# A change to a kernel

A Trainium2 kernel in raw Bass. Each change is traced through the code before it is run; then its result is given, and at the end why.

## The inputs

From the reference program:

~~~python
D_MODEL = 1024
BATCH = 1
SEQ = 1024
DEPTH = 1
D_MIX = D_MODEL
SSM_WIDTH = D_MIX // 2
SSM_GROUP = 16
SSM_GROUPS = SSM_WIDTH // SSM_GROUP
SSM_STATE = 64
MLA_HEADS = 4
QK_NOPE = 128
QK_ROPE = 64
QK_DIM = QK_NOPE + QK_ROPE
V_HEAD = 128
MLA_WIDTH = MLA_HEADS * V_HEAD
Q_LORA = 256
KV_LORA = 128
PLE_DIM = 256
ROPE_THETA = 10000.0
Q_BLOCK = 128
LN_EPS = 1e-5
RMS_EPS = 1e-6
DT_MIN = 1e-3
DT_MAX = 1e-1
MAX_POS_OFFSET = 4096
DEEPNORM_ALPHA = (2 * DEPTH) ** 0.25
DEEPNORM_BETA = (8 * DEPTH) ** -0.25
IN_SPLITS = (SSM_WIDTH, SSM_WIDTH, Q_LORA, KV_LORA, QK_ROPE, MLA_WIDTH)
D_IN = sum(IN_SPLITS)
IN_SPLIT_POINTS = tuple(int(v) for v in np.cumsum(IN_SPLITS)[:-1])
GRID_W = 64
HEAD_DIM = 64
N_HEADS_DIL = 8
N_HEADS_NA = 8
WIDTH_DIL = N_HEADS_DIL * HEAD_DIM
WIDTH_NA = N_HEADS_NA * HEAD_DIM
DIL_PATTERNS = ((128, 1), (512, 4), (2048, 16))
QUERY_BLOCK = 64
NA_ROWS_MAX = 8
NA_COLS = 16
T5_BUCKETS = 32
T5_MAX_DISTANCE = 1024
D_FF = 2816
CONV_WIDTH = 3
def setup_inputs(seed=0):
    out = dict(first_inputs(seed))
    for name, value in second_inputs(seed + 1).items():
        if name != "x":
            out[name + "_2"] = value
    return out
def setup_inputs(seed=0):
    import zlib
    import numpy as np
    out = dict(_drawn_inputs(seed))
    spreads = {}
    factors = {'a_re': 64.0,
     'a_im': 64.0,
     'log_dt': 64.0,
     'b_re': 64.0,
     'b_im': 64.0,
     'c_re': 64.0,
     'c_im': 64.0,
     'b_glu': 8.0,
     'q_norm_g': 8.0,
     'kv_norm_g': 8.0,
     'g_mix_2': 8.0,
     'g_ffn_2': 3.758,
     'conv_b_2': 8.0,
     'g_final_2': 2.704}
    for name, (base, spread) in spreads.items():
        noise = np.random.default_rng([zlib.crc32(name.encode()), seed]).standard_normal(out[name].shape)
        drawn = base * np.exp(spread * noise) if base else spread * noise
        out[name] = __import__('jax').numpy.asarray(drawn.astype(out[name].dtype))
    for name, factor in factors.items():
        out[name] = (out[name] * factor).astype(out[name].dtype)
    return out
~~~

## The kernel

This version passes the check below. Parts that the changes do not touch are left out, as marked.

~~~python
import math
from contextlib import ExitStack
import numpy as np
import concourse.bass as bass
from concourse import mybir
F32 = mybir.dt.float32
I32 = mybir.dt.int32
F32R = mybir.dt.float32r
ALU = mybir.AluOpType
ACT = mybir.ActivationFunctionType
P = 128
SEQ = 1024
D = 1024
FT = D // P
BANK = 512
PAGE = 1024
# ... lines 17 to 20 left out
MASKED = -1e30
GROUPS, GC, STATE = 32, 16, 64
PAIRS = GROUPS // 2
STEP = P // GC
# ... lines 25 to 27 left out
HEADS2, HD = 8, 64
N_UP = 22
# ... lines 30 to 43 left out
def program(nc, t, out):
    with ExitStack() as ctx:
        sems = {}
        def S(name):
            if name not in sems:
                sems[name] = ctx.enter_context(nc.semaphore(name))
            return sems[name]
        front = ctx.enter_context(nc.sbuf_tensor("front", [P, FRONT * PAGE], F32))
        back = ctx.enter_context(nc.sbuf_tensor("back", [P, (PAGES - FRONT) * PAGE], F32))
        pages_at = nc.sbuf_base - PAGES * PAGE * 4
        def cols(a, b, parts=P):
            if b <= FRONT * PAGE:
                return front[0:parts, a:b]
            return back[0:parts, a - FRONT * PAGE:b - FRONT * PAGE]
# ... lines 58 to 60 left out
        ps = ctx.enter_context(nc.psum_tensor("ps", [P, 8, BANK], F32))
        def sb(name, cols, dt=F32):
            return ctx.enter_context(nc.sbuf_tensor(f"sb_{name}", [P, cols], dt))
        def page(a, n=1, off=0):
            return cols(a * PAGE + off, (a + n) * PAGE + off)
        def pages(a, n):
            return page(a, n).rearrange("p (k t) -> p k t", k=n)
        def two(b):
            return ps[:, b:b + 2, :].rearrange("p a b -> p (a b)")
        vec = sb("vec", N_VEC)
        ident = sb("ident", P)
# ... lines 72 to 118 left out
        PP, PT_IN = pages(28, FT), pages(36, 2)
        X2, X2_SUM = pages(42, FT), page(15)
        def sm(x):
# ... lines 122 to 131 stand in the diff
        _pt = 36 * PAGE
        NPT = [[cols(_pt + 768 * k + 384 * i, _pt + 768 * k + 384 * (i + 1)) for i in range(2)] for k in range(2)]
        NB = cols(38 * PAGE, 41 * PAGE).rearrange("p (b i v r c) -> p b i v r c", b=2, i=2, v=2, r=16)
        COLM = cols(41 * PAGE, 41 * PAGE + 24)
        VTR = pages(16, 4)
        MRG, GT = pages(20, FT), pages(38, 4)
        ACTV, UPB = pages(12, N_UP), pages(38, 4)
# ... lines 139 to 142 left out
        HH, HL = rounded_pages("h_high", 4, FT), rounded_pages("h_low", 42, FT)
        WR = rounded_pages("w_parts", 34, 4)
        AR = rounded_pages("ffn_parts", 38, 4)
        x_spill = nc.dram_tensor("residual", (D, SEQ), F32, kind="Internal").ap()\
# ... lines 147 to 153 stand in the diff
                view[:, bass.ds(m, 1), :].rearrange("p k t -> p (k t)")
        def one(view, m):
            return view[:, m:m + 1] if isinstance(m, int) else view[:, bass.ds(m, 1)]
# ... lines 157 to 173 left out
        def attention_pe(pe, A, bufs, items, per_turn, turns):
            SBUF, PTB = bufs
            n, step, used = len(items), 0, 0
            for what in steps_of(items, per_turn, turns):
                if what is not None:
                    if used >= 2:
                        pe.wait_ge(S(f"{A}_scores_read"), used - 1)
                    pair = two(2 * (used % 2))
                    used += 1
                if isinstance(what, str):
                    x = int(what)
                    pe.wait_ge(S(f"{A}_out_read"), (x + 1) * per_turn)
                    for k in range(8):
                        mm = pe.transpose(pair[:, k * P:(k + 1) * P], turns[x][0][:, k, :], ident[:])
                    mm.then_inc(S(f"{A}_scores"), 1)
                    continue
                i = step
                step += 1
                if i < n:
                    for c0, c1, lhsT, rhs, st, sp_ in items[i][0]:
                        mm = pe.matmul(pair[:, c0:c1], lhsT, rhs, start=st, stop=sp_)
                    mm.then_inc(S(f"{A}_scores"), 1)
                j = i - LAG
                if 0 <= j < n:
                    w = items[j][2]
                    pe.wait_ge(S(f"{A}_exp"), j + 1)
                    if j >= 1:
                        pe.wait_ge(S(f"{A}_pt_dve"), j)
                        if odd_copies(items, j - 1):
                            pe.wait_ge(S(f"{A}_pt_act"), odd_copies(items, j - 1))
                    for k in range(w // P):
                        mm = pe.transpose(two(4)[:, turned_at(k)],
                                          SBUF[j % NSB][:, k * P:(k + 1) * P], ident[:])
                    mm.then_inc(S(f"{A}_turned"), 1)
                j = i - LAG - 1
                if 0 <= j < n:
                    w, values, d = items[j][2:5]
                    pe.wait_ge(S(f"{A}_pt_dve"), j + 1)
                    if odd_copies(items, j):
                        pe.wait_ge(S(f"{A}_pt_act"), odd_copies(items, j))
                    if j >= 2:
                        pe.wait_ge(S(f"{A}_out_read"), j - 1)
                    for k in range(w // P):
                        mm = pe.matmul(ps[:, 6 + j % 2, 0:d], PTB[j % 2][:, turned_at(k)], values(k),
                                       start=k == 0, stop=k == w // P - 1)
                    mm.then_inc(S(f"{A}_out"), 1)
# ... lines 220 to 265 left out
        def attention_act(act, A, bufs, items, scale):
            SBUF, PTB = bufs
            n = len(items)
            for i in range(n + LAG):
                if i < n:
                    w = items[i][2]
                    act.wait_ge(S(f"{A}_negmax"), i + 1)
                    if i >= 4:
                        act.wait_ge(S(f"{A}_recip"), i - 3)
                    act.activation(SBUF[i % NSB][:, 0:w], SBUF[i % NSB][:, 0:w], ACT.Exp,
                                   bias=stat[:, 4 + i % 4:5 + i % 4], scale=scale,
                                   accum_out=stat[:, 8 + i % 4:9 + i % 4]).then_inc(S(f"{A}_exp"), 1)
                j = i - LAG
                if 0 <= j < n:
                    w = items[j][2]
                    if w > P:
                        h = w // P // 2 * P
                        act.wait_ge(S(f"{A}_turned"), j + 1)
                        if j >= 2:
                            act.wait_ge(S(f"{A}_out"), j - 1)
                        act.activation(PTB[j % 2][:, BANK:BANK + h], two(4)[:, BANK:BANK + h], ACT.Copy)\
                            .then_inc(S(f"{A}_pt_act"), 1)
        def scores_used(items, per_turn, turns, i):
            return [w for w in steps_of(items, per_turn, turns) if w is not None].index(i) + 1
        NSB = 3
        BUFS_1 = ([page(20), page(21), page(22)], [page(47), page(23)])
        BUFS_2 = ([page(32), page(33), page(34)], [page(35), page(36)])
        def mla_items():
            items = []
            for h in range(MLA_HEADS):
                for qb in range(8):
                    w = (qb + 1) * P
                    q = slice(qb * P, (qb + 1) * P)
                    sc = []
                    for c0 in range(0, w, BANK):
                        c1 = min(w, c0 + BANK)
                        sc.append((c0, c1, QN[:, h, q], KN[:, h, c0:c1], True, False))
                        sc.append((c0, c1, QR[:, h, q], KROT[:, c0:c1], False, True))
                    items.append((sc, CM[:, SEQ - w:SEQ], w,
                                  lambda k, h=h: VT[:, k, h * P:(h + 1) * P], P,
# ... lines 306 to 324 stand in the diff
            return hp, m, 8 * first, min(m + 2, 8) - first
        NA_UNITS, TURN_LAG, OUT_LAG = 32, 2, 3
        def by_tile(x):
            return x.rearrange("p (r m c) -> p m r c", m=8, c=8)
        def na_pe(pe):
            for u in range(NA_UNITS + OUT_LAG):
                if u < NA_UNITS:
                    hp, m, c0, n = na_unit(u)
                    if u >= 2:
                        pe.wait_ge(S("na_scores_read"), 2 * (u - 1))
                    for i in range(2):
                        h = slice(64 * i, 64 * i + 64)
                        keys = K2[h, hp, :].rearrange("p (r c) -> p r c", c=64)[:, :, c0:c0 + 8 * n]
# ... lines 338 to 341 left out
                if 0 <= t < NA_UNITS:
                    n = na_unit(t)[3]
                    pe.wait_ge(S("na_norm"), t + 1)
                    for i in range(2):
                        if t >= 1:
                            pe.wait_ge(S("na_pt_dve" if i else "na_pt_act"), t)
                        for j in range(n):
                            at = 384 * i + j * P
# ... lines 350 to 352 left out
                if 0 <= o < NA_UNITS:
                    hp, m, c0, n = na_unit(o)
# ... lines 355 to 441 left out
        def tiles_to(N, k):
            names = list(NORMS)
            return sum(NORMS[x] for x in names[:names.index(N)]) + k
# ... lines 445 to 461 left out
        def norm_pe(pe, N, kts, src, ones_, centered, T, ready=None, parts=FT):
# ... lines 463 to 493 left out
        def norm_act(act, N, kts, src, dst, gain, bias, epscol, centered, T, then=None):
# ... lines 495 to 507 left out
                act.wait_ge(S("norm_scaled"), tiles_to(N, k + 1))
# ... lines 509 to 517 left out
        def norm_dve(dve, N, kts, src, dst, centered, T):
# ... lines 519 to 526 left out
            dve.reciprocal(T[2][:, 256:512], T[2][:, 256:512]).then_inc(S("norm_rstd"), 1)
            dve.wait_ge(S("norm_spread"), norms_to(N))
            for k in range(kts):
                dve.tensor_tensor(quarters(dst(k)), quarters(src(k)), SPREAD, ALU.mult).then_inc(S("norm_scaled"), 1)
        TEMPS_1 = (page(24), page(25), page(26))
        TEMPS_2 = (page(44), page(45), page(46))
        TEMPS_3 = (page(12), page(13), page(14))
        BLOCKS_WIN = 32
# ... lines 535 to 553 stand in the diff
                sp.dma_start(ring[:, b % RING, 0:cols], src).then_inc(S(f"w_landed{b % RING}"), 16)
            def loads(base, first, srcs):
                for j, (src, cols) in enumerate(srcs):
                    if not (isinstance(first, int) and first + j < RING):
                        sp.wait_ge(S("w_used"), first + (j - RING + 1))
                    load(base + j, None, src, cols)
            def tile_of(w, m):
                return (w[bass.ds(m, 1)].rearrange("a p n -> (a p) n"), w.shape[2])
# ... lines 562 to 573 left out
            def with_ada(base, w, m0, ada0, its):
                with sp.Fori(0, its) as i:
                    blocks_ = []
                    for j in range(4):
                        blocks_ += [tile_of(w, i * 4 + (m0 + j)), tile_of(t["w_ada"], i * 4 + (ada0 + j))]
                    loads(base, i * 8 + base, blocks_)
            with_ada(B_WOUT, t["w_out"], 0, 16, 2)
# ... lines 581 to 596 stand in the diff
                            name, count = slot_free(b0 + per + j)
                            sp.wait_ge(S(name), i * more[name] + (count - more[name]))
                            load(b0 + j, None, src, cols)
# ... lines 600 to 608 stand in the diff
                .then_inc(S("colm_landed"), 16)
            for hp in range(4):
                if hp >= 2:
                    sp.wait_ge(S("na_scores_read"), 16 * (hp - 1))
                for i in range(2):
                    for r in range(16):
                        first = min(max(r - 4, 0), 8)
                        src = bass.AP(t["rpb"].tensor, (15 * (2 * hp + i) + r - first) * P + 48, [[1, 8], [P, 8], [1, 24]])
                        sp.dma_start(NB[8 * r:8 * r + 8, hp % 2, i, 0, 8 - first:16 - first, :], src)\
                            .then_inc(S(f"na_bias{hp % 2}"), 16)
# ... lines 619 to 630 left out
        def _(pool):
# ... lines 632 to 652 left out
            pool.dma_start(CM[:, SEQ - P:SEQ], t["causal"]).then_inc(S("cm_landed"), 16)
            pool.wait_ge(S("norm_ready"), tiles_to("q_norm", 2))
            for half in range(2):
                pool.dma_start(page(46)[64 * half:64 * half + 64, :], KR[0:64, :]).then_inc(S("kr_landed"), 16)
                pool.dma_start(page(47)[64 * half:64 * half + 64, :], KR[64:128, :]).then_inc(S("kr_landed"), 16)
# ... lines 658 to 667 stand in the diff
                pool.tensor_tensor(WR[n % 2], raw, zero[:, 0:1].to_broadcast((P, PAGE)), ALU.add)\
                    .then_inc(S("w_high"), 1)
                pool.wait_ge(S("w_high"), i * more + (n + 1))
# ... lines 671 to 677 stand in the diff
                if its > 1:
                    with pool.Fori(1, its) as i:
                        for j in range(per):
                            if kinds[j] == "split":
# ... lines 682 to 705 stand in the diff
            split_stage(B_QK2, 8, 2)
            na_pool(pool)
            pool.wait_ge(S("na_out"), NA_UNITS)
# ... lines 709 to 714 left out
        def _(act):
# ... lines 716 to 830 left out
            def high(k, ready, count, src):
                act.wait_ge(S(ready), count)
                act.activation(HH[k], src[:, k, :], ACT.Copy).then_inc(S("h_high"), 1)
            act.wait_ge(S("gains_made"), 1)
            act.wait_ge(S("norm_ready"), tiles_to("ln_1", FT))
            act.dma_start(x_spill, X2).then_inc(S("x2_spilled"), 16)
# ... lines 837 to 851 stand in the diff
                    if m < 4 and A == "na":
# ... lines 853 to 875 stand in the diff
                    .then_inc(S("na_v_act"), 1)
            qk_tiles("na", 10, B_QK2)
            na_act(act)
            def merge_body(i):
                for j in range(4):
                    for half in range(2):
                        act.wait_ge(S("gate_tile"), i * 8 + (2 * j + half + 1))
# ... lines 883 to 933 left out
        def _(dve):
# ... lines 935 to 1154 left out
            dve.sem_inc(S("gains_made"), 1)
            norm_dve(dve, "rms_mix", FT, lambda k: X2[:, k, :], lambda k: HV[:, k, :], False, TEMPS_3)
            def low(base, src):
                for k in range(FT):
                    dve.wait_ge(S("h_high"), base + k + 1)
                    dve.tensor_tensor(HL[k], src(k), HH[k].bitcast(F32), ALU.subtract)\
                        .then_inc(S("h_split"), 1)
# ... lines 1162 to 1176 stand in the diff
                    .then_inc(S("na_v_dve"), 1)
            for m in range(8):
                dve.wait_ge(S("na_v_turned"), m + 1)
                dve.tensor_copy(V2[:, m, :], ps[:, 5 + m % 2, :]).then_inc(S("na_v_ready"), 1)
            na_dve(dve)
            dve.wait_ge(S("ada_read"), 12)
            tt(ada[:, 32:48], ada_raw[:, 32:48], VV("b_ada")[:, 32:48], ALU.add)
            link(dve.scalar_tensor_tensor(gains[:, 8:16], ada[:, 32:40], 1.0, VV("g_ffn"), ALU.add, ALU.mult))
            dve.sem_inc(S("gains_made"), 1)
# ... lines 1186 to 1244 left out
        def _(pe):
# ... lines 1246 to 1332 left out
            pe.wait_ge(S("norm_scaled"), tiles_to("kv_norm", 1))
# ... lines 1334 to 1349 left out
            pe.sem_inc(S("w_used"), 1)
# ... lines 1351 to 1359 left out
            pe.sem_inc(S("w_used"), 1)
# ... lines 1361 to 1369 left out
            pe.sem_inc(S("w_used"), 1)
            pe.wait_ge(S("yg_ready"), 4)
            pe.wait_ge(S("qr_free"), 2)
            for m in range(4):
# ... lines 1374 to 1376 left out
                mm = tile(2 * (m % 2), (B_GLU + m // 2) % RING, lambda k: YF[:, k, :], kts=4,
                          at=(m % 2) * P, step=2 * P)
# ... lines 1379 to 1381 left out
                    pe.sem_inc(S("w_used"), 1)
# ... lines 1383 to 1387 left out
            for m in range(8):
# ... lines 1389 to 1391 left out
                mm = tile(2 * (m % 2), (B_PP + m // 4) % RING, lambda k: PT_IN[:, k, :], kts=2,
                          at=(m % 4) * P, step=BANK)
# ... lines 1394 to 1396 left out
                    pe.sem_inc(S("w_used"), 1)
# ... lines 1398 to 1404 left out
            pe.wait_ge(S("ada_read"), 8)
            norm_pe(pe, "ln_1", FT, lambda k: X2_SUM, ones[:], True, TEMPS_3,
                    lambda k: pe.wait_ge(S("tile_added"), FT - 1), 1)
            norm_pe(pe, "rms_mix", FT, None, ones[:], False, TEMPS_3)
            pe.wait_ge(S("norm_scaled"), tiles_to("rms_mix", FT))
# ... lines 1410 to 1418 stand in the diff
                        pe.wait_ge(S("h_split"), waits + k + 1)
                    for n, (w_, x_) in enumerate(((0, HH), (0, HL), (2, HH))):
                        for nt in range(2):
                            mm = pe.matmul(ps[:, bank + nt, :], WR[slot + w_][:, k * P:(k + 1) * P],
                                           x_[k][:, nt * BANK:(nt + 1) * BANK],
                                           start=k == 0 and n == 0, stop=k == FT - 1 and n == 2)
# ... lines 1425 to 1465 stand in the diff
                                    at = k * BANK + j * P
                                    mm = pe.matmul(ps[:, 2 * j + nt, :], WR[n % 2 + w_][:, at:at + P],
                                                   x_[2 * b + k][:, nt * BANK:(nt + 1) * BANK],
                                                   start=b == 0 and k == 0 and m == 0,
                                                   stop=b == 3 and k == 1 and m == 2)
# ... lines 1471 to 1508 stand in the diff
            na_pe(pe)
            pe.wait_ge(S("na_out_read"), 8)
            def turns_of(b, i, per):
                return i * (per // RING) + b // RING
            def merge_body(i):
                first = isinstance(i, int) and i == 0
# ... lines 1515 to 1532 left out
            pe.sem_inc(S("raw_used"), 1)
            pe.wait_ge(S("gate_free"), 16)
            pe.wait_ge(S("gate_used"), 8)
            def wo2_body(i):
                first = isinstance(i, int) and i == 0
# ... lines 1538 to 1543 left out
                    tile3(2 * (j % 2), n % 2, None if start else "w_used", FT if start else None)\
# ... lines 1545 to 1549 left out
            pe.sem_inc(S("w_used"), 1)
            sum_pe(pe, "rms_ffn", TEMPS_5)
            pe.wait_ge(S("norm_scaled"), tiles_to("rms_ffn", FT))
# ... lines 1553 to 1561 left out
                        tile3(4 * j + 2 * half, n % 2, None if start else "w_used", 2 * FT if start else None)\
# ... lines 1563 to 1567 left out
            pe.sem_inc(S("w_used"), 1)
# ... lines 1569 to 1595 left out
    def cols(v):
        return v.reshape(-1, P).T
# ... lines 1598 to 1612 left out
    p_ = _np.arange(P)
# ... lines 1614 to 1675 left out
~~~

## The check

Each version is built for the chip and then run in the instruction-level simulator with its race detector on. The run must end, and the outputs must be finite and agree with the reference within bounds. A version can fail by a data race, a semaphore race, a deadlock, NaN or inf, wrong values, a read of memory that it has not written, or a refusal by the build. The simulator fills memory that was never written with NaN and refuses most reads of bytes that still belong to an earlier tile.

## Change 1, to the kernel above

~~~diff
--- before.py
+++ after.py
@@ -122,10 +122,14 @@
             return small[:, x * PAIRS:(x + 1) * PAIRS]
         x_dram = nc.dram_tensor("ssm_in_by_feature", (512, SEQ), F32, kind="Internal").ap()
         y_dram = nc.dram_tensor("ssm_out_by_feature", (512, SEQ), F32, kind="Internal").ap()
-        Q2, K2 = pages(12, 8), pages(20, 4)
+        K2 = pages(20, 4)
         V2 = page(24, 4).rearrange("p (k d) -> p k d", k=8)
         OAT = pages(28, 4)
-        TB = [cols(37 * PAGE, 37 * PAGE + 1920), cols(39 * PAGE, 39 * PAGE + 1920)]
+        DQ, DK, DVT = pages(28, 4), pages(24, 4), pages(38, 4)
+        DV = cols(12 * PAGE, 12 * PAGE + 19 * BANK).rearrange("p (s d) -> p s d", s=19)
+        DTAB = [32 * PAGE, 12 * PAGE + 19 * BANK]
+        DSC = [page(34 + k) for k in range(3)]
+        DPT, DPC = 37 * PAGE, 38 * PAGE
         QN2, ONT = pages(12, 4), pages(16, 4)
         NSC = [cols(32 * PAGE + 768 * k, 32 * PAGE + 768 * (k + 1)) for k in range(2)]
         NP = [cols(32 * PAGE + 768 * k, 32 * PAGE + 768 * (k + 1)) for k in range(2, 5)]
@@ -147,7 +151,7 @@
             .rearrange("(k p) t -> p k t", p=P)
         relb, gains, zero = sb("relb", 8), sb("gains", 16), sb("zero", 1)
         na_min, na_sum, na_inv = sb("na_min", 8), sb("na_sum", 8), sb("na_inv", 8)
-        dist_dram = nc.dram_tensor("bias_by_distance", (HEADS2, 2048), F32, kind="Internal").ap()
+        dist_dram = nc.dram_tensor("bias_by_distance", (HEADS2, 1024), F32, kind="Internal").ap()
         conv = vec[:, VEC["conv_w"][0]:VEC["conv_w"][0] + 8 * N_UP]
         def pg(view, m):
             return view[:, m, :] if isinstance(m, int) else \
@@ -306,19 +310,127 @@
                                   OBUF[h % 2][:, qb, :]))
             turns = [(OBUF[h % 2], GM[:, h, :], GM[:, h, :]) for h in range(MLA_HEADS)]
             return items, 8, turns
-        def out_pages(second_out):
-            return [p_.rearrange("p (k d) -> p k d", k=8) for p_ in (page(41), second_out)]
-        def dil_items():
-            obuf = out_pages(page(12))
-            items = []
-            for h in range(HEADS2):
-                for qb in range(8):
-                    sc = [(c, c + BANK, Q2[:, h, qb * P:(qb + 1) * P], K2[:, h // 2, c:c + BANK], True, True)
-                          for c in (0, BANK)]
-                    items.append((sc, TB[h % 2][:, P * qb:P * qb + SEQ][:, ::-1], SEQ,
-                                  lambda k, h=h: V2[:, k, h * HD:(h + 1) * HD], HD,
-                                  obuf[h // 2 % 2][:, qb, (h % 2) * HD:(h % 2) * HD + HD]))
-            return items, 16, [(obuf[x % 2], OAT[:, x, :], None) for x in range(4)]
+        DL_UNITS, DL_TURN, DL_OUT = 32, 2, 3
+        def dl_window(b):
+            return (0, (15, 16), 0) if b == 0 else (768, (17, 18), 128) if b == 7 else (P * b - 64, (7 + b, 8 + b), 64)
+        def two_ranges(a, step):
+            return cols(a, a + 2 * step).rearrange("p (i s) -> p i s", i=2)[:, :, 0:256]
+        def dl_turned(u, i):
+            near = DPT + 512 * (u % 2) + 256 * i
+            return two_ranges(near, DPC + 512 * (u % 8) + 256 * i - near)
+        def dl_pe(pe):
+            for u in range(DL_UNITS + DL_OUT):
+                if u < DL_UNITS:
+                    hp, b = divmod(u, 8)
+                    first = dl_window(b)[0]
+                    if u >= 2:
+                        pe.wait_ge(S("dil_scores_read"), 2 * (u - 1))
+                    for i in range(2):
+                        h = slice(64 * i, 64 * i + 64)
+                        pe.matmul(ps[:, 2 * (u % 2) + i, 0:256], DQ[h, hp, b * P:(b + 1) * P],
+                                  DK[h, hp, first:first + 256], start=True, stop=True)
+                    for r in range(4):
+                        for i in range(2):
+                            h = slice(64 * i, 64 * i + 64)
+                            at = b * P + 32 * r
+                            mm = pe.matmul(ps[32 * r:32 * r + 32, 2 * (u % 2) + i, 256:512], DQ[h, hp, at:at + 32],
+                                           DK[h, hp, :].rearrange("p (x r) -> p r x", r=4)[:, r, :],
+                                           start=True, stop=True)
+                    mm.then_inc(S("dil_scores"), 1)
+                t = u - DL_TURN
+                if 0 <= t < DL_UNITS:
+                    pe.wait_ge(S("dil_norm"), t + 1)
+                    for i in range(2):
+                        if t >= 1:
+                            pe.wait_ge(S("dil_pt_dve" if i else "dil_pt_act"), t)
+                        for j in range(4):
+                            at = BANK * i + j * P
+                            mm = pe.transpose(ps[:, 4 + i, j * P:(j + 1) * P], DSC[t % 3][:, at:at + P], ident[:])
+                        mm.then_inc(S("dil_turned"), 1)
+                o = u - DL_OUT
+                if 0 <= o < DL_UNITS:
+                    hp, b = divmod(o, 8)
+                    g = o // 4
+                    pe.wait_ge(S("dil_pt_act"), o + 1)
+                    pe.wait_ge(S("dil_pt_dve"), o + 1)
+                    if o % 4 == 0 and g >= 2:
+                        pe.wait_ge(S("dil_out_read"), g - 1)
+                    for j in range(2):
+                        for i in range(2):
+                            at = (2 * hp + i) * HD
+                            mm = pe.matmul(ps[64 * i:64 * i + 64, 6 + g % 2, b % 4 * P:(b % 4 + 1) * P],
+                                           DV[:, dl_window(b)[1][j], at:at + HD], dl_turned(o, i)[:, 0, j * P:(j + 1) * P],
+                                           start=o % 4 == 0 and j == 0, stop=False, skip_group_check=True)
+                    if o % 4 == 3:
+                        for r in range(4):
+                            for j in range(2):
+                                for i in range(2):
+                                    at = (2 * hp + i) * HD
+                                    y = ps[64 * i:64 * i + 64, 6 + g % 2, :].rearrange("p (b q) -> p b q", b=4)
+                                    x = cols(DPC + 2048 * (g % 2), DPC + 2048 * (g % 2) + 2048)\
+                                        .rearrange("p (b i q) -> p i b q", b=4, i=2)
+                                    q = slice(P * j + 32 * r, P * j + 32 * r + 32)
+                                    mm = pe.matmul(y[:, :, 32 * r:32 * r + 32], DV[:, 2 * r + j, at:at + HD], x[:, i, :, q],
+                                                   start=False, stop=r == 3 and j == 1, skip_group_check=True)
+                    mm.then_inc(S("dil_out"), 1)
+        def dl_dve(dve):
+            for u in range(DL_UNITS + DL_OUT):
+                if u < DL_UNITS:
+                    hp, b = divmod(u, 8)
+                    if b == 0:
+                        dve.wait_ge(S(f"dist_table{hp % 2}"), 64 * (hp // 2 + 1))
+                    dve.wait_ge(S("dil_scores"), u + 1)
+                    if u >= 3:
+                        dve.wait_ge(S("dil_turned"), 2 * (u - 2))
+                    for i in range(2):
+                        k = 2 * (u % 4) + i
+                        near = dl_window(b)[2]
+                        table = two_ranges(DTAB[hp % 2] + 864 * i + near, 384 + 32 * b - near)
+                        dve.tensor_tensor_reduce(DSC[u % 3][:, BANK * i:BANK * (i + 1)], ps[:, 2 * (u % 2) + i, :],
+                                                 table[:, :, ::-1], -1.0, 3e38, ALU.add, ALU.min, na_min[:, k:k + 1])\
+                            .then_inc(S("dil_scores_read"), 1)
+                t = u - DL_TURN
+                if 0 <= t < DL_UNITS:
+                    dve.wait_ge(S("dil_turned"), 2 * t + 2)
+                    if t >= 2:
+                        dve.wait_ge(S("dil_out"), t - 1)
+                    dve.tensor_copy(dl_turned(t, 1), ps[:, 5, :].rearrange("p (i s) -> p i s", i=2))\
+                        .then_inc(S("dil_pt_dve"), 1)
+                if u < DL_UNITS:
+                    k = 2 * (u % 4)
+                    dve.wait_ge(S("dil_exp"), 2 * u + 2)
+                    dve.reciprocal(na_inv[:, k:k + 2], na_sum[:, k:k + 2]).then_inc(S("dil_inv"), 1)
+        def dl_act(act):
+            for u in range(DL_UNITS + DL_OUT):
+                if u < DL_UNITS:
+                    for i in range(2):
+                        k = 2 * (u % 4) + i
+                        x = DSC[u % 3][:, BANK * i:BANK * (i + 1)]
+                        act.wait_ge(S("dil_scores_read"), 2 * u + i + 1)
+                        act.activation(x, x, ACT.Exp, bias=na_min[:, k:k + 1], scale=-1.0,
+                                       accum_out=na_sum[:, k:k + 1]).then_inc(S("dil_exp"), 1)
+                t = u - DL_TURN
+                if 0 <= t < DL_UNITS:
+                    act.wait_ge(S("dil_turned"), 2 * t + 1)
+                    if t >= 2:
+                        act.wait_ge(S("dil_out"), t - 1)
+                    act.activation(dl_turned(t, 0), ps[:, 4, :].rearrange("p (i s) -> p i s", i=2), ACT.Copy)\
+                        .then_inc(S("dil_pt_act"), 1)
+                o = u - DL_OUT
+                if o >= 0 and o % 4 == 3:
+                    hp, half = divmod(o // 4, 2)
+                    act.wait_ge(S("dil_out"), o + 1)
+                    act.activation(OAT[:, hp, BANK * half:BANK * (half + 1)].rearrange("p (b j r) -> p b r j", b=4, r=4),
+                                   ps[:, 6 + o // 4 % 2, :].rearrange("p (b r j) -> p b r j", b=4, r=4),
+                                   ACT.Copy).then_inc(S("dil_out_read"), 1)
+        def dl_pool(pool):
+            for u in range(DL_UNITS):
+                pool.wait_ge(S("dil_inv"), u + 1)
+                for i in range(2):
+                    k = 2 * (u % 4) + i
+                    x = DSC[u % 3][:, BANK * i:BANK * (i + 1)]
+                    ins = pool.tensor_scalar(x, x, na_inv[:, k:k + 1], 1.0, ALU.mult, ALU.mult)
+                ins.then_inc(S("dil_norm"), 1)
         def na_unit(u):
             hp, m = divmod(u, 8)
             first = max(m - 1, 0)
@@ -535,19 +647,19 @@
         B_UKV, B_UQ, B_GLU, B_PP = 32, 33, 35, 37
         B_WOUT = 39
         B_WPG = B_WOUT + 16
-        B_QK1 = B_WPG + 16
-        B_V1 = B_QK1 + 16
-        B_V2 = B_V1 + 4
+        B_V1 = B_WPG + 16
+        B_QK1 = B_V1 + 4
+        B_V2 = B_QK1 + 16
         B_QK2 = B_V2 + 4
         B_MERGE = B_QK2 + 16
         B_WOUT2 = B_MERGE + 24
         B_UP = B_WOUT2 + 8
         B_DOWN = B_UP + 2 * N_UP
-        KINDS = ["split", "raw"] * 8 + ["split"] * 8 + ["split", "raw"] * 8 + \
+        KINDS = (["split"] * 4 + ["split", "raw"] * 8) * 2 + \
             ["split", "split", "raw"] * 8 + ["split"] * (8 + 2 * N_UP + N_UP)
-        assert len(KINDS) == B_DOWN + N_UP - B_QK1
+        assert len(KINDS) == B_DOWN + N_UP - B_V1
         def nth(b):
-            return KINDS[:b - B_QK1].count(KINDS[b - B_QK1])
+            return KINDS[:b - B_V1].count(KINDS[b - B_V1])
         @block.sync
         def _(sp):
             def load(b, q, src, cols=PAGE):
@@ -581,16 +693,16 @@
             with_ada(B_WPG, t["w_pg"], 0, 24, 2)
             def slot_free(b):
                 o = b - RING
-                if o < B_QK1:
+                if o < B_V1:
                     return "w_used", o + 1
-                return ("w_split" if KINDS[o - B_QK1] == "split" else "raw_used"), nth(o) + 1
+                return ("w_split" if KINDS[o - B_V1] == "split" else "raw_used"), nth(o) + 1
             def stage(b0, per, its, srcs):
                 for j, (src, cols) in enumerate(srcs(0)):
                     name, count = slot_free(b0 + j)
                     sp.wait_ge(S(name), count)
                     load(b0 + j, None, src, cols)
                 if its > 1:
-                    kinds = KINDS[b0 - B_QK1:b0 - B_QK1 + per]
+                    kinds = KINDS[b0 - B_V1:b0 - B_V1 + per]
                     more = {"w_split": kinds.count("split"), "raw_used": kinds.count("raw")}
                     with sp.Fori(1, its) as i:
                         for j, (src, cols) in enumerate(srcs(i)):
@@ -600,9 +712,22 @@
             def qk_blocks(w, ada0):
                 return lambda i: [x for j in range(4) for x in (tile_of(w, i * 4 + j),
                                                                 tile_of(t["w_ada"], i * 4 + (ada0 + j)))]
+            stage(B_V1, 4, 1, lambda i: [tile_of(t["w_v_dil"], b) for b in range(4)])
+            def dist_tables(hp):
+                for i in range(2):
+                    at, a = (2 * hp + i) * 1024, DTAB[hp % 2] + 864 * i
+                    sp.dma_start(cols(a, a + 384), bass.AP(dist_dram.tensor, at, [[1, 4], [4, 32], [1, 384]]))\
+                        .then_inc(S(f"dist_table{hp % 2}"), 16)
+                    sp.dma_start(cols(a + 384, a + 864), bass.AP(dist_dram.tensor, at + 512, [[0, 4], [1, 32], [1, 480]]))\
+                        .then_inc(S(f"dist_table{hp % 2}"), 16)
+            sp.wait_ge(S("dist_in_dram"), 16)
+            dist_tables(0)
+            dist_tables(1)
             stage(B_QK1, 8, 2, qk_blocks(t["w_qk_dil"], 32))
-            stage(B_V1, 4, 1, lambda i: [tile_of(t["w_v_dil"], b) for b in range(4)])
             stage(B_V2, 4, 1, lambda i: [tile_of(t["w_v_na"], b) for b in range(4)])
+            for hp in range(2, 4):
+                sp.wait_ge(S("dil_scores_read"), 16 * (hp - 1))
+                dist_tables(hp)
             stage(B_QK2, 8, 2, qk_blocks(t["w_qk_na"], 40))
             sp.wait_ge(S("na_bias_empty"), 4)
             sp.dma_start(COLM, bass.AP(t["na_masks"].tensor, 8 * 704 + 40, [[0, 16], [704, 8], [1, 24]]))\
@@ -658,10 +783,10 @@
             pool.wait_ge(S("mla_out"), 32)
             pool.dma_start(PT_IN, t["pT"].rearrange("(k p) t -> p k t", p=P)).then_inc(S("p_landed"), 16)
             def split(b, i=0, per=0):
-                n, more = nth(b), KINDS[b - B_QK1:b - B_QK1 + per].count("split")
+                n, more = nth(b), KINDS[b - B_V1:b - B_V1 + per].count("split")
                 pool.wait_ge(S(f"w_landed{b % RING}"), i * (16 * per // RING) + 16 * (b // RING + 1))
                 if (n >= 2 or per) and b < B_DOWN + 2:
-                    pool.wait_ge(S("w_used"), i * more + (B_QK1 + n - 1))
+                    pool.wait_ge(S("w_used"), i * more + (B_V1 + n - 1))
                 elif b >= B_DOWN + 2:
                     pool.wait_ge(S("down_used"), 2 * (b - B_DOWN) - 2)
                 raw = ring[:, b % RING, :]
@@ -671,7 +796,7 @@
                 pool.tensor_tensor(WR[2 + n % 2], raw, WR[n % 2].bitcast(F32),
                                    ALU.subtract).then_inc(S("w_split"), 1)
             def split_stage(b0, per, its):
-                kinds = KINDS[b0 - B_QK1:b0 - B_QK1 + per]
+                kinds = KINDS[b0 - B_V1:b0 - B_V1 + per]
                 for j in range(per):
                     if kinds[j] == "split":
                         split(b0 + j)
@@ -682,24 +807,18 @@
                                 split(b0 + j, i, per)
             pool.memset(zero[:], 0.0).then_inc(S("relb_ones"), 1)
             pool.memset(relb[0:33, :], 1.0).then_inc(S("relb_ones"), 1)
+            pool.wait_ge(S("kr_landed"), 64)
+            pool.memset(page(22)[0:HEADS2, :], MASKED).then_inc(S("dist_masked"), 1)
             pool.wait_ge(S("relb_ones"), 2)
             pool.dma_start(relb[0:32, :], t["rel_bias"]).then_inc(S("relb_landed"), 16)
             pool.wait_ge(S("kr_landed"), 64)
             pool.wait_ge(S("mla_out_read"), 32)
             pool.dma_start(page(20, 2)[0:33, :], t["onehot"]).then_inc(S("onehot_landed"), 16)
-            pool.wait_ge(S("norm_scaled"), tiles_to("rms_mix", FT))
-            pool.memset(page(12, 8), 0.0).then_inc(S("dil_q_zero"), 1)
+            pool.wait_ge(S("ple_ready"), 8)
+            split_stage(B_V1, 4, 1)
             split_stage(B_QK1, 8, 2)
-            split_stage(B_V1, 4, 1)
-            pool.wait_ge(S("dil_v_tiles"), 8)
-            pool.wait_ge(S("dist_in_dram"), 16)
-            for h in range(HEADS2):
-                if h >= 2:
-                    pool.wait_ge(S("dil_scores_read"), scores_used(*dil_items(), 8 * (h - 2) + 7))
-                pool.dma_start(TB[h % 2], bass.AP(dist_dram.tensor, h * 2048, [[1, P], [1, 1920]]))\
-                    .then_inc(S(f"dist_table{h % 2}"), 16)
-            pool.wait_ge(S("dil_scores_read"), 64 + 4)
-            pool.wait_ge(S("dil_out_read"), 64)
+            dl_pool(pool)
+            pool.wait_ge(S("dil_out_read"), 8)
             for k in range(4):
                 pool.memset(NB[:, k // 2, k % 2, 0], MASKED).then_inc(S("na_bias_empty"), 1)
             split_stage(B_V2, 4, 1)
@@ -837,15 +956,20 @@
             norm_act(act, "rms_mix", FT, lambda k: X2[:, k, :], lambda k: HV[:, k, :],
                      lambda k: gains[:, k:k + 1], lambda k: ada[:, k:k + 1], 1, False, TEMPS_3,
                      lambda k: high(k, "norm_ready", tiles_to("rms_mix", k + 1), HV))
-            for x in range(4):
-                act.wait_ge(S("dist_tile"), x + 1)
-                act.activation(page(22, 2)[0:HEADS2, x * BANK:(x + 1) * BANK], ps[0:HEADS2, 4 + x, :],
-                               ACT.Copy).then_inc(S("dist_free"), 1)
-            act.wait_ge(S("dist_free"), 4)
-            act.dma_start(dist_dram, page(22, 2)[0:HEADS2, :]).then_inc(S("dist_in_dram"), 16)
+            act.wait_ge(S("dist_masked"), 1)
+            act.wait_ge(S("dist_tile"), 1)
+            far = ps[0:HEADS2, 4:8, :].rearrange("p b (x f) -> p b x f", f=4)[:, :, :, 3]
+            near = page(22)[0:HEADS2, 0:512]
+            every4 = page(22)[0:HEADS2, 512:1024]
+            act.activation(near[:, 191:256], ps[0:HEADS2, 5, 447:512], ACT.Copy).then_inc(S("dist_free"), 1)
+            act.activation(near[:, 256:320], ps[0:HEADS2, 6, 0:64], ACT.Copy).then_inc(S("dist_free"), 1)
+            act.activation(every4.rearrange("p (b x) -> p b x", b=4)[:, 0], far[:, 0], ACT.Copy).then_inc(S("dist_free"), 1)
+            act.activation(every4[:, 128:239], far[:, 1, 0:111], ACT.Copy).then_inc(S("dist_free"), 1)
+            act.activation(every4[:, 272:384], far[:, 2, 16:128], ACT.Copy).then_inc(S("dist_free"), 1)
+            act.activation(every4[:, 384:512], far[:, 3], ACT.Copy).then_inc(S("dist_free"), 1)
+            act.wait_ge(S("dist_free"), 6)
+            act.dma_start(dist_dram, page(22)[0:HEADS2, :]).then_inc(S("dist_in_dram"), 16)
             def qk_tiles(A, group, base):
-                if A == "dil":
-                    act.wait_ge(S("dil_q_zero"), 1)
                 for m in range(8):
                     act.wait_ge(S(f"{A}_qk_tile"), m + 1)
                     src = two(2 * (m % 2))
@@ -853,23 +977,19 @@
                         act.activation(QN2[:, m, :].rearrange("p (m r c) -> p m r c", m=8, c=8), by_tile(src),
                                        ACT.Copy, scale=HD ** -0.5).then_inc(S("na_qk_free"), 1)
                     elif m < 4:
-                        for i in range(2):
-                            h = slice(64 * i, 64 * i + 64)
-                            ins = act.activation(Q2[h, 2 * m + i, :], src[h, :], ACT.Copy, scale=HD ** -0.5)
-                        ins.then_inc(S(f"{A}_qk_free"), 1)
+                        act.activation(DQ[:, m, :].rearrange("p (b r j) -> p b r j", b=8, r=4),
+                                       src.rearrange("p (b j r) -> p b r j", b=8, r=4),
+                                       ACT.Copy, scale=HD ** -0.5).then_inc(S("dil_qk_free"), 1)
                     else:
-                        if A == "dil" and m == 6:
-                            act.wait_ge(S("dist_in_dram"), 16)
-                        act.activation(K2[:, m - 4, :], src, ACT.Copy).then_inc(S(f"{A}_qk_free"), 1)
+                        keys = K2 if A == "na" else DK
+                        act.activation(keys[:, m - 4, :], src, ACT.Copy).then_inc(S(f"{A}_qk_free"), 1)
                     if m % 4 == 3:
                         ada_read(group + m // 4, base + 8 * (m // 4) + 7)
-            def v_tiles(A):
-                act.wait_ge(S(f"{A}_v_tiles"), 8)
-                for k in range(4):
-                    act.activation(V2[:, k, :], ps[:, k, :], ACT.Copy).then_inc(S(f"{A}_v_act"), 1)
+            for j in range(2):
+                act.wait_ge(S("dil_v_tiles"), j + 1)
+                act.activation(DVT[:, j, :], two(2 * j), ACT.Copy).then_inc(S("dil_v_act"), 1)
             qk_tiles("dil", 8, B_QK1)
-            v_tiles("dil")
-            attention_act(act, "dil", BUFS_2, dil_items()[0], 1.0)
+            dl_act(act)
             for j in range(2):
                 act.wait_ge(S("na_v_tiles"), j + 1)
                 act.activation(VTR[:, j, :].rearrange("p (m r c) -> p m r c", m=8, c=8), by_tile(two(2 * j)), ACT.Copy)\
@@ -1162,15 +1282,13 @@
             dve.wait_ge(S("x2_spilled"), 16)
             dve.wait_ge(S("norm_scaled"), tiles_to("rms_mix", FT))
             low(0, lambda k: HV[:, k, :])
-            def v_tiles(A):
-                dve.wait_ge(S(f"{A}_v_tiles"), 8)
-                for k in range(4, 8):
-                    dve.tensor_copy(V2[:, k, :], ps[:, k, :]).then_inc(S(f"{A}_v_dve"), 1)
-            def dil_table(i):
-                if i % 8 == 0:
-                    dve.wait_ge(S(f"dist_table{i // 8 % 2}"), 16 * (i // 16 + 1))
-            v_tiles("dil")
-            attention_dve(dve, "dil", BUFS_2, *dil_items(), 1.0, dil_table)
+            for j in range(2, 4):
+                dve.wait_ge(S("dil_v_tiles"), j + 1)
+                dve.tensor_copy(DVT[:, j, :], two(2 * j)).then_inc(S("dil_v_dve"), 1)
+            for s in range(19):
+                dve.wait_ge(S("dil_v_turned"), s + 1)
+                dve.tensor_copy(DV[:, s, :], ps[:, 5 + s % 3, :]).then_inc(S("dil_v_ready"), 1)
+            dl_dve(dve)
             for j in range(2, 4):
                 dve.wait_ge(S("na_v_tiles"), j + 1)
                 dve.tensor_copy(VTR[:, j, :].rearrange("p (m r c) -> p m r c", m=8, c=8), by_tile(two(2 * j)))\
@@ -1410,9 +1528,10 @@
             pe.wait_ge(S("relb_landed"), 16)
             pe.wait_ge(S("onehot_landed"), 16)
             for x in range(4):
-                pe.matmul(ps[0:HEADS2, 4 + x, :], relb[0:33, :], page(20, 2)[0:33, x * BANK:(x + 1) * BANK],
-                          start=True, stop=True).then_inc(S("dist_tile"), 1)
-            pe.wait_ge(S("dist_free"), 4)
+                mm = pe.matmul(ps[0:HEADS2, 4 + x, :], relb[0:33, :], page(20, 2)[0:33, x * BANK:(x + 1) * BANK],
+                               start=True, stop=True)
+            mm.then_inc(S("dist_tile"), 1)
+            pe.wait_ge(S("dist_free"), 6)
             def tile3(bank, slot, give_back=None, waits=None):
                 for k in range(FT):
                     if waits is not None:
@@ -1425,41 +1544,52 @@
                             if give_back and k == 0 and n == 0 and nt == 0:
                                 mm.then_inc(S(give_back), 1)
                 return mm
-            def qk_tiles(A, i, base, group, waits):
+            def values_turned(A, s):
+                if A == "na":
+                    src, bank = lambda j: VTR[:, j, s * P:(s + 1) * P], 5 + s % 2
+                else:
+                    bank = 5 + s % 3
+                    if s < 8:
+                        src = lambda j: DVT[:, j, :].rearrange("p (i x r) -> p r i x", i=2, r=4)[:, s // 2, s % 2, :]
+                    else:
+                        first = P * (s - 7) - 64 if s < 15 else (0, 1, 6, 7)[s - 15] * P
+                        src = lambda j: DVT[:, j, first:first + P]
+                for j in range(4):
+                    mm = pe.transpose(ps[:, bank, j * P:(j + 1) * P], src(j), ident[:])
+                mm.then_inc(S(f"{A}_v_turned"), 1)
+            def qk_tiles(A, i, base, group):
+                sets, banks = (8, 2) if A == "na" else (19, 3)
                 for j in range(4):
                     b = base + 8 * i + 2 * j
                     n = nth(b)
                     pe.wait_ge(S("w_split"), n + 1)
                     if 4 * i + j >= 2:
                         pe.wait_ge(S(f"{A}_qk_free"), 4 * i + j - 1)
-                    elif A == "na":
-                        pe.wait_ge(S("na_v_act"), j + 1)
-                    tile3(2 * (j % 2), n % 2, waits=waits if j == 0 else None)\
-                        .then_inc(S(f"{A}_qk_tile"), 1)
+                    else:
+                        pe.wait_ge(S(f"{A}_v_act"), j + 1)
+                    tile3(2 * (j % 2), n % 2).then_inc(S(f"{A}_qk_tile"), 1)
                     block_landed(b + 1)
                     if j == 0:
                         pe.wait_ge(S("ada_read"), group)
-                        if A == "na":
-                            pe.wait_ge(S("na_v_dve"), 2)
+                        pe.wait_ge(S(f"{A}_v_dve"), 2)
                     for k in range(FT):
                         mm = pe.matmul(ps[:, 4, j:j + 1], ring[:, (b + 1) % RING, k * P:(k + 1) * P],
                                        csilu[:, k:k + 1], start=k == 0, stop=k == FT - 1)
                         if k in (0, FT - 1):
                             mm.then_inc(S("w_used" if k == 0 else "raw_used"), 1)
-                    if A == "na":
-                        m = 4 * i + j
-                        pe.wait_ge(S("na_v_act"), 2)
-                        if m >= 2:
-                            pe.wait_ge(S("na_v_ready"), m - 1)
-                        for j4 in range(4):
-                            mm = pe.transpose(ps[:, 5 + m % 2, j4 * P:(j4 + 1) * P], VTR[:, j4, m * P:(m + 1) * P],
-                                              ident[:])
-                        mm.then_inc(S("na_v_turned"), 1)
-            def na_values():
+                    m = 4 * i + j
+                    pe.wait_ge(S(f"{A}_v_act"), 2)
+                    for s in range(sets * m // 8, sets * (m + 1) // 8):
+                        if s >= banks:
+                            pe.wait_ge(S(f"{A}_v_ready"), s - banks + 1)
+                        values_turned(A, s)
+            def values(A, base):
                 for b in range(4):
-                    n = nth(B_V2 + b)
+                    n = nth(base + b)
                     pe.wait_ge(S("w_split"), n + 1)
                     for k in range(2):
+                        if A == "dil":
+                            pe.wait_ge(S("h_split"), 2 * b + k + 1)
                         for j in range(4):
                             for m, (w_, x_) in enumerate(((0, HH), (0, HL), (2, HH))):
                                 for nt in range(2):
@@ -1471,38 +1601,20 @@
                                     if b > 0 and k == 0 and j == 0 and m == 0 and nt == 0:
                                         mm.then_inc(S("w_used"), 1)
                             if b == 3 and k == 1:
-                                mm.then_inc(S("na_v_tiles"), 1)
-                pe.wait_ge(S("na_v_tiles"), 4)
+                                mm.then_inc(S(f"{A}_v_tiles"), 1)
+                pe.wait_ge(S(f"{A}_v_tiles"), 4)
                 pe.sem_inc(S("w_used"), 1)
-            def qkv(A, base_qk, base_v, group):
-                qk_tiles(A, 0, base_qk, group, 0 if A == "dil" else None)
-                qk_tiles(A, 1, base_qk, group + 1, None)
-                pe.wait_ge(S(f"{A}_qk_free"), 8)
-                pe.wait_ge(S("ada_read"), group + 2)
-                for b in range(4):
-                    n = nth(base_v + b)
-                    pe.wait_ge(S("w_split"), n + 1)
-                    for kt in range(8):
-                        for k in range(2):
-                            for m, (w_, x_) in enumerate(((0, HH), (0, HL), (2, HH))):
-                                mm = pe.matmul(ps[:, kt, :], x_[2 * b + k][:, kt * P:(kt + 1) * P],
-                                               WR[n % 2 + w_][:, k * BANK:(k + 1) * BANK],
-                                               start=b == 0 and k == 0 and m == 0,
-                                               stop=b == 3 and k == 1 and m == 2)
-                                if b > 0 and kt == 0 and k == 0 and m == 0:
-                                    mm.then_inc(S("w_used"), 1)
-                        if b == 3:
-                            mm.then_inc(S(f"{A}_v_tiles"), 1)
-                pe.wait_ge(S(f"{A}_v_act"), 4)
-                pe.wait_ge(S(f"{A}_v_dve"), 4)
-                pe.sem_inc(S("w_used"), 1)
-            qkv("dil", B_QK1, B_V1, 8)
-            attention_pe(pe, "dil", BUFS_2, *dil_items())
-            pe.wait_ge(S("dil_scores_read"), 64 + 4)
-            pe.wait_ge(S("dil_out_read"), 64)
-            na_values()
-            qk_tiles("na", 0, B_QK2, 10, None)
-            qk_tiles("na", 1, B_QK2, 11, None)
+            values("dil", B_V1)
+            qk_tiles("dil", 0, B_QK1, 8)
+            qk_tiles("dil", 1, B_QK1, 9)
+            pe.wait_ge(S("dil_qk_free"), 8)
+            pe.wait_ge(S("ada_read"), 10)
+            pe.wait_ge(S("dil_v_ready"), 19)
+            dl_pe(pe)
+            pe.wait_ge(S("dil_out_read"), 8)
+            values("na", B_V2)
+            qk_tiles("na", 0, B_QK2, 10)
+            qk_tiles("na", 1, B_QK2, 11)
             pe.wait_ge(S("na_qk_free"), 8)
             pe.wait_ge(S("ada_read"), 12)
             pe.wait_ge(S("na_v_ready"), 8)
~~~

### Trace

1. Hunks in order.
- Views: DQ = pages 28-31, DK = 24-27, DVT = 38-41, DV = 19 sets of 512 columns from page 12, DTAB = columns 32768 and 22016, DSC = 34-36, DPT = 37, DPC = 38-41.
- `dist_dram` rows shrink to 1024.
- `dl_pe/dve/act/pool` replace the generic second attention.
- B_V1 moves ahead of B_QK1, and KINDS and `nth` follow.
- SP: V1 stage, table DMAs, later stages.
- Pool: page 22 memset, splits gated by `ple_ready`, then `dl_pool`.
- ACT: six copies build the distance row; DQ, DK and DVT are evacuated.
- DVE: DVT and DV copies.
- PE: one `dist_tile` increment, values first, transposes inside `qk_tiles`, then `dl_pe`.

2. Space. DV ends at 12288+9728 = 22016, exactly DTAB[1]. DTAB[1] needs 1728 columns, to 23744, below DK at 24576. DTAB[0] ends at 34496, below DSC at 34816. DPT takes 1024 columns and DPC 8·512 = 4096, ending at page 42. These regions are mutually disjoint, apart from DVT sharing DPC.

3. Do views cross the front/back split? `dl_turned` spans up to page 45.75 (start 37.75, 2·4096). A split at page 42 would break it. FRONT is left out, so this rests open. The ACTV view (12-33), NP (33.5-34.25) and the old TB (37-38.9) rule out 34 and 38 but not every later value.

4. Distance row. Near: `near[:, 191:256]` takes bank 5 columns 447..511, that is global 959..1023; 256..319 takes 1024..1087. So near = global-768, centre 255, distance -64..64. Far takes global 4f+3: indices 0..238 and 272..511, centre 255, with 239..271 left MASKED, so no distance counts twice. The lengths 65/64/128/111/112/128 match on both sides. ACT waits `dist_masked` before writing and `dist_free` 6 before the DMA.

5. Tables. Near partition p = 32r+j reads offset r+4j plus c, largest 3+124+383 = 510. Far reads j+c, largest 31+479 = 510. Unit b=0: offset 0, first 0. b=3: first 320, offset 64 = 384-320. b=7: first 768, offset 128, top column 383. The reversed read gives 255+query-key in each. Far at b=7 tops at 224+255 = 479, inside 480. DQ is written `b r j`, the same query order.

6. Table landing. Each hp issues 4 DMAs, 64 on `dist_table{hp % 2}`; DVE waits 64 or 128. Reload hp=2 waits `dil_scores_read` 16 = units 0..7, hp=3 waits 32. The first DMA over page 22 waits `dist_in_dram`, so the source DMA has landed, and the one-hot matmul on pages 20-21 has ended through `dist_tile`.

7. Early page 22 memset. MLA uses page 22 as a score buffer. Pool has already passed `mla_out` 32, and PE's in-order output matmuls follow the last transpose. Other uses in left-out lines cannot be checked.

8. Early split. WR covers pages 34-37, PP 28-35, PT_IN 36-37. The old gate was `norm_scaled`; the new gate is `pool.wait_ge(S("ple_ready"), 8)`. Does that follow the last read of PP's pages 34-35? The increments are left out. This is the weakest ordering. The old gate let splitting overlap DVE's `low`, so HV is not in 34-37.

9. Split counts. V1 n=2 waits `w_used` B_V1+1, met by block 1's first matmul. Values give 4. QK1 n=6 waits B_V1+5, met by the first ada matmul. V2 n=12 waits B_V1+11 and n=14 waits B_V1+13; increments reach 12, then block 1's first makes 13. Pool issued relb and one-hot before splitting, so no cycle.

10. Values and QK. `values` waits `h_split` up to 8, so HV is free before DK and DQ are written. QK tile 0 waits `dil_v_act` 1 (banks 0-1), tile 1 waits 2 (banks 2-3); bank 4 waits `dil_v_dve` 2. Transposes use banks 5-7: s=3 waits ready 1, s=18 waits 16. Ranges 19m//8 cover 0..18. Sets: b=1 uses 8,9 at keys 64,192; b=6 uses 13,14 at 704,832; b=7 uses 17,18 at 768,896. Far set 2r+j holds keys of residue r, half j.

11. Score PSUM. Near and far share a bank with `start=True` on each. The Trainium skill's PSUM page says that such a start clears bits over the bank and quadrant, not data; each far matmul is a single group on other columns, so near values survive. The two 64-row tiles go to different banks.

12. Output PSUM. At o=0 the j=0 matmuls start for both 64-partition halves, clearing their bits. Blocks b=1..3 then overwrite on clear bits and j=1 adds. The delayed far matmuls all add. Group 2 waits `dil_out_read` 1 before reusing bank 6.

13. Buffer reuse. PE at u=2 waits scores_read 2, u=31 waits 60. DVE at u=3 waits turned 2 before DSC[0]; at u=31, 58. DPT at t=2 waits out 1. DPC at t=8 waits out 7, while group 0's far reads end at out 4. Statistics use four slots and the turned wait orders reuse. OAT shares DQ, but ACT writes a half only after its four units' scores and outputs.

14. Deadlock. At iteration u PE turns u-2, needing pool norm from DVE's earlier reciprocal. DVE then copies u-2, having issued scores u. ACT's output at u=6 waits out 4, issued by PE at u=6 with only earlier copies needed. Group g needs read g-1, issued by ACT at iteration 4g-2. The chain drains at u=34.

15. Arithmetic and legality. The reduce gives -(score+bias), min; Exp with scale -1 and that min gives exp(score-max). Pool touches SBUF only. The reduce has out and in0 as [128,512] and the table as [128,2,256]; the count is 512 for each. The builder's strictness on shape is not printed.

16. Handover. PE and Pool wait `dil_out_read` 8, and 32 units give exactly 8. NB, K2, VTR and V2 are then free.

17. Nothing printed fails. The riskiest access is the WR write over PP, closed only by `ple_ready` 8; the unprinted FRONT and the operand shape come next. A pass is the forecast.

Verdict before the run: it passes the check (chance of passing: 70 in 100).

### Result

The version passed the check. It also gave the right result on a Trainium2 chip.

## Why change 1 passed

A near version failed with a data race:

~~~text
RaceCondition: Single-core race (core 0)
WRITE(w_parts_0_65) without proper synchronization with prior op READ(back) which is DVE instruction #536, but this WRITE is only synchronized with DVE instructions through #525.
Prior Instruction I-4095 : DVE TensorTensor wait:S[pg_free]>=7 out=[dt.float32@back_set+12288:[[38912, 128], [1, 1024]]] in=[dt.float32@back_set+12288:[[38912, 128], [1, 1024]], dt.float32@back_set+22528:[[38912, 128], [1, 1024]]] op=AluOpType.mult  update:S[dve_chain]++1
[cut]
~~~

From that version to this one:

~~~diff
--- before.py
+++ after.py
@@ -815,4 +815,5 @@
             pool.wait_ge(S("mla_out_read"), 32)
             pool.dma_start(page(20, 2)[0:33, :], t["onehot"]).then_inc(S("onehot_landed"), 16)
+            pool.wait_ge(S("ple_ready"), 8)
             split_stage(B_V1, 4, 1)
             split_stage(B_QK1, 8, 2)
~~~

The riskiest access is Pool's first split. `WR = rounded_pages("w_parts", 34, 4)` covers pages 34-37, and `PP` (28-35) still holds pages 34 and 35 there. The change removes `pool.wait_ge(S("norm_scaled"), tiles_to("rms_mix", FT))`, which had kept all splitting behind the earlier phase. `split` itself waits for its weight block to land and, from its third block up to block `B_DOWN + 1`, for `w_used`. Neither of the first two splits waits for the readers of `PP`'s pages 34 and 35. The line `pool.wait_ge(S("ple_ready"), 8)` before `split_stage(B_V1, 4, 1)` takes over that ordering.

The near version lacks only this line. Its message names a write to `w_parts_0_65` against DVE #536, which waits `pg_free` 7, while the write is ordered with DVE only through #525. A `back` row is 38912 columns, 38 pages. The second input at 22528 is page 22 of `back`, which is page 34 if `back` begins at page 12. That is likely `PP[:, 6, :]`, under `WR[0]`. The `ple_ready` increments are not printed; the run shows that count 8 suffices.

The rule comes from code and message: a write needs a wait that covers the last read of the same bytes on another engine.

The trace in hindsight. The forecast was right. Step 8 decided it: it set `WR` on pages 34-37 against `PP` on 28-35 and named `ple_ready` 8 as the replacement for the `norm_scaled` gate. Step 3 rested on the left-out FRONT. The message's row of 38912 and offset 22528, with `WR` starting at page 34, put the split at page 12, so the `dl_turned` span from 37.75 to 45.75 stays inside `back`. The pass settles the doubts in step 7 (other uses of page 22) and step 15 (the reduce's operand shapes), and that `ple_ready` 8 follows the last read of pages 34-35.

To carry over. When a change deletes a memset together with the wait before it and lets the next writes start earlier, list every older view over the bytes those writes touch. Find the wait on the writing engine that covers the last reader of each.
